# A change to a kernel

A Trainium2 kernel in Tile. Each change is traced through the code before it is run; then its result is given, and at the end why.

## The inputs

From the reference program:

~~~python
D_MODEL = 1024
BATCH = 1
SEQ = 256
DEPTH = 1
HEAD_DIM = 64
D_MIX = D_MODEL
MOBA_HEADS = (D_MIX // 2) // HEAD_DIM
NSA_HEADS = (D_MIX // 2) // HEAD_DIM
NSA_KV_GROUPS = 2
MOBA_BLOCK = 256
MOBA_TOPK = 3
MOBA_QCHUNK = 32
NSA_CMP_LEN = 32
NSA_CMP_STRIDE = 16
NSA_CMP_HIDDEN = 256
NSA_SLC_BLOCK = 64
NSA_SLC_TOPN = 16
NSA_WINDOW = 512
NSA_QCHUNK = 64
NSA_N_GATES = 3
REL_BUCKETS = 32
REL_MAX_EXACT = REL_BUCKETS // 2
REL_MAX_DIST = 128
N_BIAS_HEADS = MOBA_HEADS + NSA_HEADS
D_FF = 2816
RMS_EPS = 1e-6
PROJ_SIZES = (MOBA_HEADS * HEAD_DIM,) * 3 + (NSA_HEADS * HEAD_DIM,) + (NSA_KV_GROUPS * HEAD_DIM,) * 6 + (NSA_HEADS * NSA_N_GATES,)
D_IN_PROJ = sum(PROJ_SIZES)
PROJ_SPLITS = tuple(int(s) for s in np.cumsum(PROJ_SIZES)[:-1])
MIX_WIDTH = D_MODEL
PLE_DIM = 256
DA_WIDTH = MIX_WIDTH // 2
DA_HEADS = 4
DA_V_DIM = DA_WIDTH // DA_HEADS
DA_HEAD_DIM = DA_V_DIM // 2
ROT_DIM = DA_HEAD_DIM // 4
ROPE_THETA = 500000.0
Q_BLOCK = 128
HG_HEADS = 4
CHUNK = 64
def setup_inputs(seed=0):
    out = dict(first_inputs(seed))
    for name, value in second_inputs(seed + 1).items():
        if name != "x":
            out[name + "_2"] = value
    return out
def setup_inputs(seed=0):
    import zlib
    import numpy as np
    out = dict(_drawn_inputs(seed))
    spreads = {}
    factors = {'cmp_pos_k': 3.38,
     'lam_q1_2': 6.765,
     'lam_k1_2': 5.739,
     'lam_q2_2': 174.272,
     'hg_lb_gamma_2': 3.766,
     'hg_norm_g_2': 2.847,
     'ffn_conv_b_2': 6.377,
     'norm_ple_g_2': 21.254,
     'lam_k2_2': 64.0,
     'da_subln_g_2': 3.359,
     'norm_ffn_g_2': 2.862}
    for name, (base, spread) in spreads.items():
        noise = np.random.default_rng([zlib.crc32(name.encode()), seed]).standard_normal(out[name].shape)
        drawn = base * np.exp(spread * noise) if base else spread * noise
        out[name] = jnp.asarray(drawn.astype(out[name].dtype))
    for name, factor in factors.items():
        out[name] = (out[name] * factor).astype(out[name].dtype)
    return out
~~~

## The kernel

This version passes the check below. Parts that the changes do not touch are left out, as marked.

~~~python
import math
import numpy as np
import concourse.bacc as bacc
import concourse.bass as bass
import concourse.tile as tile
from concourse import mybir
from concourse.bass_utils import run_bass_kernel_spmd
F32 = mybir.dt.float32
F32R = mybir.dt.float32r
I32 = mybir.dt.int32
U8 = mybir.dt.uint8
AF = mybir.ActivationFunctionType
ALU = mybir.AluOpType
AX = mybir.AxisListType
PSUM = bass.MemoryType.PSUM
DRAM = bass.MemoryType.DRAM
P = 128
S = 256
D = 1024
KD = D // P
DFF = 2816
KF = DFF // P
NEG = -1e30
# ... lines 24 to 30 stand in the diff
NG, NS, NT, NO = 4, 2, 1, 1
RM = 33
LEVELS = (1, 2, 4, 8, 16, 32, 64)
GAINS = ["norm_ffn1", "norm_mix", "norm_ffn2", "norm_final", "norm_mix_g_2", "norm_ffn_g_2", "norm_ple_g_2",
         "final_norm_g_2"]
C_GAIN = 0
C_CW = C_GAIN + 8 * len(GAINS)
C_CB = C_CW + 3 * KF
C_GAMMA = C_CB + KF
C_POS = C_GAMMA + 16
C_END = C_POS + 32
R_LAM = 0
R_SUB = 256
R_HGN = 384
R_FREQ = 512
R_END = 520
def _pieces(w):
    k, n = w.shape
    return np.ascontiguousarray(w.reshape(k // P, P, n // 256, 256).transpose(1, 2, 0, 3)).reshape(P, -1)
def _kt(w):
    k, n = w.shape
    return np.ascontiguousarray(w.reshape(k // P, P, n).transpose(1, 0, 2)).reshape(P, -1)
def _col(v):
    return np.asarray(v).reshape(-1, P).T
def _bucket(d):
    n = np.maximum(d, 0)
    nf = np.maximum(n, 1).astype(np.float32)
    large = 16 + (np.log(nf / np.float32(16)) / np.float32(math.log(8.0)) * np.float32(16)).astype(np.int32)
    return np.where(n < 16, n, np.minimum(large, 31))
def _onehot(d):
    r = np.where(d >= 0, _bucket(d), 32)
    return (np.arange(33)[:, None] == r[None, :]).astype(np.float32)
def _constants():
    ident = np.eye(P, dtype=np.float32)
# ... lines 65 to 72 left out
    vmask = ((rgn[:, None] % 32) // 16 == np.arange(P)[None, :] // 64).astype(np.float32)
    return {
        "c_ident": np.concatenate([ident, vmask], 1),
# ... lines 76 to 78 left out
def _layout(inp):
# ... lines 80 to 84 left out
    for n in ("w_ffn1_gate", "w_ffn1_up", "w_ffn1_down", "w_ffn2_gate", "w_ffn2_up", "w_ffn2_down",
              "w_ffn_gate_2", "w_ffn_up_2", "w_ffn_down_2", "w_in_2", "w_out_2", "w_ple_2", "w_ple_gate_2",
              "cmp_w1_k", "cmp_w1_v"):
        a[n] = _pieces(one(n))
    w = one("w_in")
    qb = w[:, 1536:2048].reshape(D, 2, 4, 64).transpose(0, 2, 1, 3).reshape(D, 512)
    a["w_in"] = _pieces(np.concatenate(
        [w[:, 2048:2304], w[:, 2304:2432], w[:, 2560:2688], w[:, 2432:2560], w[:, 2688:2816], qb, w[:, :1536]], 1))
    a["w_in_g"] = _kt(w[:, 2816:2840])
    wo = one("w_out")
    a["w_out"] = _pieces(np.concatenate(
# ... lines 96 to 100 left out
    cols.append(one("ffn_conv_w_2").reshape(3, KF, P).transpose(2, 1, 0).reshape(P, -1))
    cols.append(_col(one("ffn_conv_b_2")))
    cols.append(g["hg_lb_gamma_2"].reshape(2, 2, 4, P).transpose(3, 0, 1, 2).reshape(P, 16))
    for n in ("cmp_pos_k", "cmp_pos_v"):
        cols.append(one(n).reshape(16, P).T)
    a["cols"] = np.concatenate(cols, 1)
    freq = np.float32(500000.0) ** (-np.arange(8, dtype=np.float32) / np.float32(8))
    a["rows"] = np.concatenate([one(n) for n in ("lam_q1_2", "lam_k1_2", "lam_q2_2", "lam_k2_2", "da_subln_g_2",
# ... lines 109 to 112 left out
class Net:
    def __init__(self, tc, I, out, tap=None):
        self.tc, self.nc, self.I, self.out = tc, tc.nc, I, out
        self.tap = tap or (lambda name, ap: None)
        self.npiece = 0
        self.lanes = {}
        self.busy = False
        self.share = SHARE[0]
    def weave(self, lane, *gens):
        self.lanes.setdefault(lane, [1, []])[1].extend(gens)
    def tick(self):
        for lane in self.lanes.values():
            lane[0] -= 1
            if lane[0] <= 0 and lane[1]:
                self.advance(lane)
    def advance(self, lane):
        while lane[1]:
            w = next(lane[1][0], None)
            if w is not None:
                lane[0] = w
                return
            lane[1].pop(0)
    def finish(self, *names):
        for n in names:
            while self.lanes[n][1]:
                self.advance(self.lanes[n])
    def t2(self, name, dt=F32, cols=512):
        return self.p_t2.tile([P, cols], dt, tag="t2", name=name)
# ... lines 141 to 144 left out
    def pa(self, name, tag="s"):
        bufs = {"s": NS, "t": NT, "o": NO}[tag]
        return self.p_ps.tile([P, 512], F32, tag=tag, name=name, bufs=bufs)
    def piece(self, name, off, n=2048, parts=1):
# ... lines 149 to 155 left out
        def split(a, b):
            nc.scalar.copy(hi[:, a:b], raw[:, a:b])
# ... lines 158 to 178 left out
    def gemm_b(self, W, X, name, kt=KD, mid=None):
        ps = self.pg(name)
        for k in range(kt):
            if k == 5 and mid:
                next(mid)
            for m in range(2):
                self.mm3(ps[:, m * S:(m + 1) * S], W, X, m * P, k, k, k == 0 and m == 0, k == kt - 1 and m == 1)
            self.tick()
        return ps
    def gemm_a(self, W, X, name, kt=KD):
# ... lines 189 to 192 left out
        for k in range(kt):
            for tt in range(2):
                o = ps[:, tt * S:(tt + 1) * S]
                ts = slice(tt * P, (tt + 1) * P)
# ... lines 197 to 199 left out
            self.tick()
# ... lines 201 to 214 left out
    def sq_add(self, acc, xpair):
# ... lines 216 to 218 left out
        if acc is None:
# ... lines 220 to 223 left out
    def sum_col(self, acc):
        pn = self.pa("pn", "t")
        acc = acc if isinstance(acc, list) else [acc]
# ... lines 227 to 243 left out
    def bcast_ps(self, rc):
        nc = self.nc
        pb = self.pa("pb", "t")
        dg = self.p_w.tile([P, 2, P], F32, tag="dg", name="dg", bufs=1)
        nc.vector.tensor_mul(dg, self.ident[:, None, :].to_broadcast([P, 2, P]),
                             rc[:, :, None].to_broadcast([P, 2, P]))
        nc.tensor.matmul(pb[:, 0:S], lhsT=self.ones, rhs=dg.rearrange("p a b -> p (a b)"), start=True, stop=True)
        return pb
    def bcast(self, rc, name):
# ... lines 253 to 255 left out
        nc.scalar.copy(rb.rearrange("p (a b) -> p a b", a=2), pb[:, None, 0:S].to_broadcast([P, 2, S]))
        return rb
    def norm(self, acc):
        rc = self.rsqrt(self.mean_col(acc(), "ms"), 2, "rc")
        yield
        yield rc, self.bcast(rc, "rb")
# ... lines 262 to 273 left out
    def setup_late(self):
# ... lines 275 to 279 left out
        self.ident, self.vmask = cid[:, 0:P], cid[:, P:256]
    def setup_rest(self):
# ... lines 282 to 284 left out
        self.rows = p.tile([P, R_END], F32, name="rows")
        ld(out=self.rows, in_=bass.AP(tensor=I["rows"].tensor, offset=I["rows"].offset, ap=[[0, P], [1, R_END]]))
        self.level = p.tile([P, len(LEVELS), 2, P], U8, name="level")
        self.w2 = p.tile([P, 2, 2, 64], F32, name="w2")
        ld(out=self.w2, in_=I["cmp_w2"].rearrange("p (e j c) -> p e j c", e=2, j=2))
        self.wg = p.tile([P, KD * 24], F32, name="wg")
        ld(out=self.wg, in_=I["w_in_g"])
    def setup_bias(self):
# ... lines 293 to 305 left out
        ps = self.pa("pbias")
# ... lines 307 to 310 left out
        for i in range(2):
            ps = self.pa("pbias")
# ... lines 313 to 317 left out
    def load_bias(self, pair):
        t = self.t2("toep")
        d = self.d1
        self.nc.sync.dma_start(out=t.rearrange("p (h c) -> p h c", h=2), in_=bass.AP(
            tensor=d.tensor, offset=d.offset + pair * 1024, ap=[[1, P], [512, 2], [1, S]]))
        return t
    def setup_rope(self):
# ... lines 325 to 331 left out
        for tt in range(2):
            nc.vector.tensor_scalar_mul(ang[:, tt * 8:(tt + 1) * 8], self.rows[:, R_FREQ:R_FREQ + 8], pf[:, tt:tt + 1])
# ... lines 334 to 338 left out
        for shift in (0.25, 0.0):
# ... lines 340 to 353 left out
            self.rope.append(s)
    def setup_small(self):
# ... lines 356 to 358 left out
        lam = self.rows[:, R_LAM:R_LAM + 256].rearrange("p (a b c) -> p a b c", a=2, b=2)
# ... lines 360 to 388 left out
        nc.vector.tensor_scalar_mul(self.subg, self.rows[:, R_SUB:R_SUB + P], 1.0 - (0.8 - 0.6))
    def ffn(self, X, stat, wg, wu, wd, alpha, done, conv=False, first=None, aside=None):
# ... lines 391 to 395 left out
        def finish(c, pg, pu):
# ... lines 397 to 401 left out
            nc.scalar.activation(sg, t, AF.Gelu if conv else AF.Silu)
# ... lines 403 to 407 left out
            nc.scalar.copy(a, h)
            nc.gpsimd.tensor_sub(b, h, a.bitcast(F32))
            hh.append(a.rearrange("p (k t) -> p k t", k=2))
            hl.append(b.rearrange("p (k t) -> p k t", k=2))
        wait = []
        for c in range(KF // 2):
# ... lines 414 to 416 left out
            for k in range(KD):
                if c * KD + k == late:
                    next(stat)
                if c * KD + k == late + LATE:
                    rb = next(stat)[1]
# ... lines 422 to 427 left out
            if rb is None:
                wait.append((c, pg, pu))
# ... lines 430 to 433 left out
        for mp in range(4):
# ... lines 435 to 443 left out
            done(mp, ps, alpha)
    def conv(self, a, c):
        nc = self.nc
        o = self.t2("fc")
        for m in range(2):
# ... lines 449 to 451 left out
            nc.scalar.activation(om, am, AF.Identity, bias=self.cols[:, C_CB + j:C_CB + j + 1], scale=w(1))
# ... lines 453 to 457 left out
    def residual(self, gain):
        nc = self.nc
        def done(mp, ps, alpha):
            if mp == 0:
                done.X, done.acc = self.next_in(), None
            xp = self.x[:, 2 * mp:2 * mp + 2, :]
            xf = xp.rearrange("p a b -> p (a b)")
            if alpha == 1.0:
                nc.vector.tensor_add(xf, ps, xf)
            else:
                nc.vector.scalar_tensor_tensor(xf, in0=ps, scalar=alpha, in1=xf, op0=ALU.mult, op1=ALU.add)
            for j in range(2):
                self.put_in(done.X, 2 * mp + j, xp[:, j, :], gain)
            done.acc = self.sq_add(done.acc, xf)
        return done
    def out_proj(self, name, O, order, done, need=None):
        for r in range(2):
            js = (2 * r, 2 * r + 1)
            pcs = [self.wide(name, j) for j in js]
            pss = [self.pg("pout") for _ in js]
            head, tail = (order[:6], order[6:]) if r == 0 else ([], order)
            def step(k, W, ps, start, stop):
                if need:
                    need(k)
                for m in range(2):
                    self.mm3(ps[:, m * S:(m + 1) * S], W, O[k // 2], m * P, k, k % 2, start and m == 0, stop and m == 1)
                self.tick()
            for n, k in enumerate(head):
                for W, ps in zip(pcs, pss):
                    step(k, W, ps, n == 0, False)
            for j, W, ps in zip(js, pcs, pss):
                for n, k in enumerate(tail):
                    step(k, W, ps, not head and n == 0, n == len(tail) - 1)
                done(j, ps, 1.0)
    def split(self, dst, src):
        self.nc.scalar.copy(dst[0], src)
        self.nc.vector.tensor_sub(dst[1], src, dst[0].bitcast(F32))
# ... lines 495 to 501 stand in the diff
        nc.tensor.matmul(s[:, P:384], lhsT=q[:, P:S], rhs=k[:, 0:S], start=True, stop=True)
        lg = self.p_w.tile([P, 384], F32, tag="lg", name="lg", bufs=2)
        e = self.p_w.tile([P, 384], F32, tag="ee", name="ee", bufs=3)
        nm = self.small(2, "nm")
        den = self.small(2, "den")
        rng = (slice(0, P), slice(P, 384))
        for i, (sl, bs) in enumerate(zip(rng, (bias[:, P:S], bias[:, 0:S]))):
            nc.vector.tensor_tensor_reduce(lg[:, sl], s[:, sl], bs, op0=ALU.add, op1=ALU.min, scale=-1.0,
                                           scalar=1e20, accum_out=nm[:, i:i + 1])
            nc.scalar.activation(e[:, sl], lg[:, sl], AF.Exp, bias=nm[:, i:i + 1], scale=-1.0,
                                 accum_out=den[:, i:i + 1])
        nc.vector.reciprocal(den, den)
        for i, sl in enumerate(rng):
            if gate is None:
                nc.vector.tensor_scalar_mul(e[:, sl], e[:, sl], den[:, i:i + 1])
# ... lines 517 to 528 stand in the diff
        nc.tensor.matmul(po[:, P:S], lhsT=v1, rhs=pt[:, S:384], start=False, stop=stop)
    def evac_b(self, ps, rb, name):
        t = self.t2(name)
        self.nc.vector.tensor_mul(t, ps, rb)
        return t.rearrange("p (a b) -> p a b", a=2)
    def evac_q(self, ps, rb, name):
        t = self.t2(name)
        self.nc.vector.scalar_tensor_tensor(
            self.view(t, P - 1, [P, 4], [-1, P]), in0=ps.rearrange("p (a b) -> p a b", a=4), scalar=0.125,
            in1=rb.rearrange("p (a b) -> p a b", a=4), op0=ALU.mult, op1=ALU.mult)
        return t.rearrange("p (a b) -> p a b", a=2)
    def evac_a(self, ps, rc, name):
        t = self.t2(name)
        for tt in range(2):
            self.nc.scalar.mul(t[:, tt * S:(tt + 1) * S], ps[:, tt * S:(tt + 1) * S], rc[:, tt:tt + 1])
        return t.rearrange("p (a b) -> p a b", a=2)
    def blocks(self, ps, e, rb, pos):
        nc = self.nc
        c2 = self.t2("c2")
        c3 = c2.rearrange("p (g t) -> p g t", g=2)
        src = ps[:, e * S:(e + 1) * S]
        for g in range(2):
            r = slice(g * 64, g * 64 + 64)
            nc.vector.tensor_mul(c3[0:64, g, :], src[r, :], rb[r, 0:S])
            nc.vector.tensor_mul(c3[64:P, g, 0:S - 1], src[r, 1:S], rb[r, 1:S])
        bt = self.t2("cb")
        nc.gpsimd.memset(bt, 0.0)
        b4 = bt.rearrange("p (i g n) -> p i g n", i=16, g=2)
        nc.vector.tensor_add(b4[:, :, :, 0:15], self.view(c2, 0, [2, 16], [S, 2], [16, 15]),
                             self.view(self.cols, pos, [1, 16], [0, 2], [0, 15]))
        bh = [self.t2("cbh", F32R).rearrange("p (i c) -> p i c", c=64) for _ in range(2)]
        for h in range(2):
            src = bt[:, h * 256:(h + 1) * 256].rearrange("p (i c) -> p i c", c=32)
# ... lines 562 to 568 stand in the diff
            wh, wl = self.piece(w1, h * 2048)
            for i in range(8):
                n = h * 8 + i
                one = lambda st, sp: nc.tensor.matmul(ph[0:64, 0:S], lhsT=bh[h][:, i, :], rhs=wh[:, i, :], start=st,
                                                      stop=sp)
                two = lambda: nc.tensor.matmul(ph[0:32, 0:S], lhsT=bh[h][:, i, 0:32], rhs=wl[:, i, :], start=False,
                                               stop=False)
                if n < 15:
                    one(n == 0, False)
                    two()
# ... lines 579 to 592 stand in the diff
        pc = self.gemm_b(self.wide("w_in", 0), X, "pkc")
        pk = self.gemm_b(self.wide("w_in", 1), X, "pks", mid=stat)
        rc, rb = next(stat)
        bk = self.blocks(pc, 0, rb, C_POS)
        bv = self.blocks(pc, 1, rb, C_POS + 16)
        kT = self.evac_b(pk, rb, "ksw")
        pv = self.gemm_a(self.wide("w_in", 2), X, "pvs")
        V = self.evac_a(pv, rc, "vsw")
        gh = self.p_w.tile([P, KD, 24], F32R, tag="gh", name="gh", bufs=1)
        gl = self.p_w.tile([P, KD, 24], F32R, tag="gl", name="gl", bufs=1)
        g3 = self.wg.rearrange("p (k c) -> p k c", c=24)
        nc.scalar.copy(gh, g3)
        nc.vector.tensor_sub(gl, g3, gh.bitcast(F32))
        pgt = self.pa("pgt")
        for k in range(KD):
            for n, (w, x) in enumerate(((gh, X[0]), (gh, X[1]), (gl, X[0]))):
                nc.tensor.matmul(pgt[0:24, 0:S], lhsT=w[:, k, :], rhs=x[:, k, :], start=k == 0 and n == 0,
                                 stop=k == KD - 1 and n == 2)
        gt = self.t2("gt")
# ... lines 612 to 683 stand in the diff
        for tt in range(2):
            for a in range(8):
                nc.sync.dma_start(
# ... lines 687 to 692 stand in the diff
                nc.tensor.matmul(s[:, tt * P + r * 32:tt * P + r * 32 + 32], lhsT=qb[r][:, tt * P:(tt + 1) * P],
                                 rhs=kbd, start=True, stop=True)
        lg = self.t2("clg")[:, 0:S]
        l3 = lg.rearrange("p (h n) -> p h n", n=16)
        nc.vector.tensor_add(lg, s[:, 0:S], bias.rearrange("p a b -> p (a b)"))
        m = self.small(16, "cm")
        nc.vector.tensor_reduce(m, l3, axis=AX.X, op=ALU.max)
        nc.vector.tensor_scalar_max(m, m, -1e29)
        nc.vector.tensor_sub(l3, l3, m[:, :, None].to_broadcast([P, 16, 16]))
        nc.scalar.activation(lg, lg, AF.Exp)
        den = self.small(16, "cden")
        nc.vector.tensor_reduce(den, l3, axis=AX.X, op=ALU.add)
        nc.vector.tensor_scalar_max(den, den, 1e-30)
        nc.vector.reciprocal(den, den)
        gv = gates.rearrange("p t (g r b) -> p t r g b", g=2, r=4)
        d4 = den.rearrange("p (t r g) -> p t r g", t=2, r=4)
# ... lines 709 to 720 stand in the diff
        sig = {}
        for d, ps in enumerate((ps_f, ps_b)):
            z = self.t2("hz")
            nc.vector.tensor_mul(z, ps, rb)
            for sg in (1, -1):
                t = self.t2("hs")
                nc.scalar.activation(t, z, AF.Sigmoid, scale=float(sg))
                sig[d, sg] = t.rearrange("p (a b) -> p a b", a=2)
        out = [None] * 2
        heads = [self.hgrn_head(q, sig, j, i, out) for i in range(2)]
        return out, heads
    def hgrn_head(self, q, sig, j, i, out):
        nc = self.nc
        if True:
            h = 2 * j + i
            F, K, Q = self.t2("hf"), self.t2("hk"), self.t2("hqq")
            for d in range(2):
                sl = slice(d * S, (d + 1) * S)
                nc.vector.tensor_scalar(F[:, sl], sig[d, 1][:, i, :], scalar1=self.oml[:, d, h:h + 1],
                                        scalar2=self.lb[:, d, h:h + 1], op0=ALU.mult, op1=ALU.add)
                nc.scalar.mul(K[:, sl], sig[d, -1][:, i, :], self.oml[:, d, h:h + 1])
            kd = self.t2("hkd")[:, 0:S]
            nc.gpsimd.tensor_add(kd, K[:, 0:S], K[:, S:512])
            f3 = F.rearrange("p (d t) -> p d t", d=2)
            nc.vector.tensor_mul(Q.rearrange("p (d t) -> p d t", d=2), f3,
                                 q[:, i, :][:, None, :].to_broadcast([P, 2, S]))
            A = self.t2("hA")
            a3 = A.rearrange("p (s t) -> p s t", s=2)
            ad = self.view(A, 0, [384, 2], [1, P])
            yield W_HD
            pd = self.pa("hd_ps")
            for tt in range(2):
                ts = slice(tt * P, (tt + 1) * P)
                nc.tensor.matmul(pd[:, ts], lhsT=kd[:, ts], rhs=q[:, i, ts], start=True, stop=True)
            nc.vector.tensor_mul(ad, pd[:, 0:S].rearrange("p (a b) -> p a b", a=2),
                                 self.ident[:, None, :].to_broadcast([P, 2, P]))
            T = F
            for li, L in enumerate(LEVELS):
# ... lines 759 to 763 left out
                nc.scalar.copy(kc.rearrange("p (a b c) -> p a b c", b=2, c=L), kv)
                yield W_HL
                pl = self.pa("hl_ps")
# ... lines 767 to 778 left out
            yield W_HX
            px = self.pa("hx_ps")
            nc.tensor.matmul(px[:, 0:P], lhsT=K[:, 0:P], rhs=Q[:, P:S], start=True, stop=True)
            nc.tensor.matmul(px[:, P:S], lhsT=K[:, S + P:512], rhs=Q[:, S:S + P], start=True, stop=True)
            nc.scalar.copy(self.view(A, P, [P, 2], [1, P]), px[:, 0:S].rearrange("p (a b) -> p a b", a=2))
            out[i] = a3
            yield 1
    @staticmethod
# ... lines 787 to 789 left out
    def rope_in(self, t):
# ... lines 791 to 793 left out
        cos, sin = (self.rope[i][:, :, None, :].to_broadcast([P, 2, 4, 8]) for i in range(2))
# ... lines 795 to 801 left out
    def heads_t(self, t, scale, name):
        nc = self.nc
        pt = self.pa("ht_ps", "t")
        for i in range(2):
            for tt in range(2):
                nc.tensor.transpose(pt[:, i * S + tt * P:i * S + tt * P + P], t[:, tt, i * P:(i + 1) * P], self.ident)
        r = self.t2(name)
        if scale == 1.0:
            nc.scalar.copy(r, pt)
        else:
            nc.scalar.mul(r, pt, scale)
        return r.rearrange("p (a b) -> p a b", a=2)
    def head_norm(self, po, scale, name):
        nc = self.nc
        sq = self.t2("hnsq")
        nc.scalar.activation(sq, po, AF.Square)
# ... lines 818 to 823 left out
        nc.vector.tensor_mul(o3, po.rearrange("p (h c) -> p h c", h=4), rs[:, :, None].to_broadcast([P, 4, P]))
        if scale is not None:
            nc.vector.tensor_mul(o3, o3, scale)
        return o
    def to_out(self, o, dst):
        nc = self.nc
        pt = self.pa("ot_ps", "t")
        for i in range(2):
            for tt in range(2):
                c = tt * S + i * P
                nc.tensor.transpose(pt[:, i * S + tt * P:i * S + tt * P + P], o[:, c:c + P], self.ident)
        self.split(dst, pt.rearrange("p (a b) -> p a b", a=2))
    def mixer2(self, X, stat, done):
# ... lines 837 to 839 left out
        O = [None] * 4
        def to_out(i, o):
            O[i] = tuple(self.t2(n, F32R).rearrange("p (a b) -> p a b", a=2) for n in ("oh", "ol"))
            self.to_out(o, O[i])
        A = []
        for j in range(2):
            pq = self.gemm_b(piece(6 + j), X, "phq")
            pf = self.gemm_b(piece(8 + j), X, "phf", mid=None if j else stat)
            if j == 0:
                rc, rb = next(stat)
            pb = self.gemm_b(piece(10 + j), X, "phb")
            a, heads = self.hgrn(pq, pf, pb, j, rb)
            A.append(a)
            for n, h in enumerate(heads):
                self.weave(f"h{n % NL}", h)
        gn = self.rows[:, None, R_HGN:R_HGN + P].to_broadcast([P, 4, P])
        sub = self.subg[:, None, :].to_broadcast([P, 4, P])
        hgo = [None] * 2
        def diff(j):
            q = self.evac_a(self.gemm_a(piece(j), X, "pda"), rc, "da")
            self.rope_in(q)
            k = self.evac_a(self.gemm_a(piece(2 + j), X, "pda"), rc, "da")
            self.rope_in(k)
            q = self.heads_t(q, 0.125, "daT")
            dv = self.evac_a(self.gemm_a(piece(4 + j), X, "pdv"), rc, "dv")
            k = self.heads_t(k, 1.0, "daT")
            self.weave("d", self.diff_pair(q, k, dv, sub, lambda o: to_out(j, o)))
        def values(j):
            hv = self.evac_a(self.gemm_a(piece(12 + j), X, "phv"), rc, "hv")
            self.weave("v", self.hgrn_out(A[j], hv, hgo, j))
        def gate(j):
            pg = self.gemm_a(piece(14 + j), X, "phg")
            sg = self.t2("hg")
            for tt in range(2):
                nc.scalar.activation(sg[:, tt * S:(tt + 1) * S], pg[:, tt * S:(tt + 1) * S], AF.Silu,
                                     scale=rc[:, tt:tt + 1])
            s4 = sg.rearrange("p (q c) -> p q c", c=P)
            nc.gpsimd.tensor_mul(s4, s4, gn)
            def chain():
                while hgo[j] is None:
                    yield 1
                nc.vector.tensor_mul(sg, sg, hgo[j])
                yield W_D[4]
                to_out(2 + j, sg)
            self.weave("g", chain())
        for f, j in ORDER2:
            {"d": diff, "v": values, "g": gate}[f](j)
        def need(k):
            while O[k // 2] is None:
                self.tick()
        self.out_proj("w_out_2", O, OUT2, done, need)
    def hgrn_out(self, A, hv, hgo, j):
# ... lines 892 to 897 stand in the diff
                for st in range(2):
# ... lines 899 to 904 stand in the diff
        self.busy = True
        po = self.pa("po", "o")
        prev = None
        for i, tt in ((0, 0), (0, 1), (1, 0), (1, 1), (2, 0)):
            head = None
            if i < 2:
                head = self.diff_head(q[:, i, tt * P:(tt + 1) * P], k[:, i, :],
                                      [dv[:, st, i * P:(i + 1) * P] for st in range(2)],
                                      po[:, tt * S + i * P:tt * S + i * P + P])
                next(head)
                yield W_D[0]
            if prev:
                next(prev)
                yield W_D[1]
                next(prev, None)
# ... lines 920 to 927 stand in the diff
        nc = self.nc
        nm, den = self.small(2, "dnm"), self.small(2, "dden")
        e = self.t2("de")
        for m in range(2):
            r = slice(m * 64, m * 64 + 64)
            s = self.pa("sd_ps")
            nc.tensor.matmul(s[:, 0:S], lhsT=q[r, :], rhs=k[r, :], start=True, stop=True)
            nc.vector.tensor_reduce(nm[:, m:m + 1], s[:, 0:S], axis=AX.X, op=ALU.max, negate=True)
            nc.scalar.activation(e[:, m * S:(m + 1) * S], s[:, 0:S], AF.Exp, bias=nm[:, m:m + 1],
                                 accum_out=den[:, m:m + 1])
        nc.vector.reciprocal(den, den)
        nc.vector.tensor_mul(den[:, 1:2], den[:, 1:2], self.nlam)
        w = e[:, 0:S]
        nc.vector.tensor_scalar_mul(w, w, den[:, 0:1])
        nc.vector.scalar_tensor_tensor(w, in0=e[:, S:512], scalar=den[:, 1:2], in1=w, op0=ALU.mult, op1=ALU.add)
        yield
        pt = self.pa("dt_ps", "t")
        for i in range(2):
            nc.tensor.transpose(pt[:, i * P:(i + 1) * P], w[:, i * P:(i + 1) * P], self.ident)
        wt = self.p_w.tile([P, S], F32, tag="kc", name="dwt", bufs=4)
        nc.vector.tensor_copy(wt, pt[:, 0:S])
        yield
        for i in range(2):
            nc.tensor.matmul(po, lhsT=wt[:, i * P:(i + 1) * P], rhs=v[i], start=i == 0, stop=i == 1)
    def build(self, stop=None):
        nc, tc = self.nc, self.tc
        from contextlib import ExitStack
        with ExitStack() as es:
            pool = lambda name, bufs, **kw: es.enter_context(tc.tile_pool(name=name, bufs=bufs, **kw))
            self.p_c = pool("const", 1)
            self.p_raw = pool("raw", 3)
            self.p_hi = pool("hi", 4)
            self.p_lo = pool("lo", 4)
            self.p_x = pool("x", 1)
# ... lines 962 to 967 left out
            X = self.next_in()
            G, U = (self.piece(n, 0, parts=0) for n in ("w_ffn1_gate", "w_ffn1_up"))
            for k0, n in ((0, 1), (1, 1), (2, 2), (4, 2), (6, 2)):
                c = slice(k0 * S, (k0 + n) * S)
# ... lines 972 to 989 left out
            self.tap("x1", self.x)
            r2 = self.residual("norm_ffn2")
            self.mixer1(r1.X, self.norm(lambda: r1.acc), r2)
            self.tap("x2", self.x)
# ... lines 994 to 997 left out
            self.tap("x4", self.x)
# ... lines 999 to 1001 left out
            self.tap("x5", self.x)
            self.ple(r5.X, self.norm(lambda: r5.acc))
    def residual_final(self):
        nc = self.nc
        def done(mp, ps, alpha):
            if mp == 0:
                done.X, done.acc, done.accg = self.next_in(), None, None
# ... lines 1009 to 1013 left out
            for j in range(2):
                nc.scalar.mul(xg[:, 2 * mp + j, :], xp[:, j * S:(j + 1) * S], self.gain("norm_final", 2 * mp + j))
                self.put_in(done.X, 2 * mp + j, xg[:, 2 * mp + j, :], "norm_mix_g_2")
            done.acc = self.sq_add(done.acc, xp)
            done.accg = self.sq_add(done.accg, xg[:, 2 * mp:2 * mp + 2, :].rearrange("p a b -> p (a b)"))
        def stat():
            r1 = self.rsqrt(self.mean_col(done.acc, "ms1"), 2, "r1")
            pn = self.sum_col(done.accg)
# ... lines 1022 to 1028 left out
            yield
# ... lines 1030 to 1034 left out
            yield rc, rb
        return done, stat
    def load_p(self):
        nc = self.nc
        pt = self.p_raw.tile([P, 512], F32, tag="raw", name="pT")
        nc.sync.dma_start(out=pt, in_=self.I["pT"])
        ph, pl = (self.p_w.tile([P, 512], F32R, tag=n, name=n, bufs=1) for n in ("ph", "pl"))
        nc.scalar.copy(ph, pt)
        nc.vector.tensor_sub(pl, pt, ph.bitcast(F32))
        self.Pm = (ph.rearrange("p (k t) -> p k t", k=2), pl.rearrange("p (k t) -> p k t", k=2))
    def ple(self, X, stat):
# ... lines 1046 to 1049 left out
        for j in range(4):
# ... lines 1051 to 1053 left out
            nc.scalar.copy(t, ps)
            pw.append(t)
        acc, rb, xg = None, None, []
        for j in range(4):
# ... lines 1058 to 1066 left out
            if rb is None:
                rb = next(stat)[1]
            t, g, sq = self.t2("pgs"), self.t2("pxg"), self.t2("psq")
            for m in range(2):
                sl = slice(m * S, (m + 1) * S)
# ... lines 1072 to 1080 left out
            xg.append(g)
            if j < 3:
                if acc is not None:
# ... lines 1084 to 1088 left out
        nc.scalar.copy(rb.rearrange("p (a b) -> p a b", a=2), pb[:, None, 0:S].to_broadcast([P, 2, S]))
        nc.gpsimd.tensor_mul(xg[3], xg[3], rb)
        for j in range(4):
            for m in range(2 if j < 3 else 1):
                n = 1 if j < 3 else 2
                sl = slice(m * S, (m + n) * S)
# ... lines 1095 to 1109 left out
~~~

## The check

Each version is built for the chip and then run in the instruction-level simulator with its race detector on. The run must end, and the outputs must be finite and agree with the reference within bounds. A version can fail by a data race, a semaphore race, a deadlock, NaN or inf, wrong values, a read of memory that it has not written, or a refusal by the build. The simulator fills memory that was never written with NaN and refuses most reads of bytes that still belong to an earlier tile. Tile gives a tile its slot at its first write; tiles of one tag take their slots in the order in which the code first writes them, while other ready work may be reordered; a deadlock over slots is found when the kernel is built. The race detector takes semaphore waits and drains, with what follows from them, as order. Queue order serves between TensorE's matmuls and transposes, except in the row-tile case below; on another engine it does not order a compute instruction's write after an earlier compute instruction's read, whatever the distance. It also counts as data races, when nothing orders them, two engines on one PSUM bank and 32-partition quadrant, reads included; two matmuls from different row tiles of one tiling mode into one bank and quadrant; and two Pool instructions in which different Q7 cores both read or both write the same 16 partitions, the cores being counted from each operand's start partition. A wait on an engine's compute instruction covers its earlier compute instructions. Most reads of SBUF or PSUM bytes last written under another tensor's name are refused, padding included.

## Change 1, to the kernel above

~~~diff
--- before.py
+++ after.py
@@ -24,7 +24,9 @@
 EPS = 1e-6
 LATE = 3
 NL, W_HD, W_HL, W_HX = 2, 3, 5, 2
-W_D = 2, 2, 1, 5, 2
+W_C = 3, 1, 6
+W_M = 1, 1, 1
+W_D = 1, 2, 1, 5, 4
 ORDER2 = [("d", 0), ("v", 0), ("v", 1), ("d", 1), ("g", 0), ("g", 1)]
 OUT2 = [0, 1, 4, 5, 6, 7, 2, 3]
 SHARE = [5, 5, 5]
@@ -495,7 +497,7 @@
     def split_q(self, dst, i, po):
         v = [d[:, i, :].rearrange("p (a b) -> p a b", a=2) for d in dst]
         self.split(v, self.view(po, P - 1, [P, 2], [-1, P]))
-    def attn_map(self, q, k, bias, gate=None):
+    def attn_map(self, q, k, bias, gate, pv):
         nc = self.nc
         s = self.pa("s_ps")
         nc.tensor.matmul(s[:, 0:P], lhsT=q[:, 0:P], rhs=k[:, 0:P], start=True, stop=True)
@@ -517,12 +519,33 @@
             else:
                 nc.vector.tensor_scalar(e[:, sl], e[:, sl], scalar1=den[:, i:i + 1], scalar2=gate(i), op0=ALU.mult,
                                         op1=ALU.mult)
+        yield
         pt = self.pa("pt_ps", "t")
         for i in range(3):
             nc.tensor.transpose(pt[:, i * P:(i + 1) * P], e[:, i * P:(i + 1) * P], self.ident)
         r = self.p_w.tile([P, 384], F32, tag="pt", name="pt", bufs=3)
         nc.vector.tensor_copy(r, pt[:, 0:384])
-        return r
+        yield
+        pv(r)
+    def pipeline(self, chains, waits):
+        prev = None
+        for c in chains:
+            if isinstance(c, int):
+                yield c
+                continue
+            next(c)
+            yield waits[0]
+            if prev:
+                yield from self.rest(prev, waits)
+            prev = c
+        yield from self.rest(prev, waits)
+    @staticmethod
+    def rest(c, waits):
+        next(c)
+        yield waits[1]
+        next(c, None)
+        if waits[2]:
+            yield waits[2]
     def pv(self, po, v0, v1, pt, start, stop):
         nc = self.nc
         nc.tensor.matmul(po[:, 0:S], lhsT=v0, rhs=pt[:, 0:S], start=start, stop=False)
@@ -562,7 +585,7 @@
             nc.scalar.copy(bh[h][:, :, 0:32], src)
             nc.vector.tensor_sub(bh[h][:, :, 32:64], src, bh[h][:, :, 0:32].bitcast(F32))
         return bh
-    def compress(self, bh, w1):
+    def compress(self, bh, w1, use):
         nc = self.nc
         ph = self.pa("ph")
         for h in range(2):
@@ -579,14 +602,19 @@
                 else:
                     two()
                     one(False, True)
-        t = self.t2("ch")
-        nc.scalar.copy(t[0:32, 0:S], ph[32:64, 0:S])
-        nc.vector.tensor_add(t[0:32, 0:S], ph[0:32, 0:S], t[0:32, 0:S])
-        nc.scalar.activation(t[0:32, 0:S], t[0:32, 0:S], AF.Silu)
-        pt = self.pa("pct", "t")
-        for j in range(2):
-            nc.tensor.transpose(pt[:, j * 32:(j + 1) * 32], t[0:32, j * P:(j + 1) * P], self.ident[0:32, 0:32])
-        return pt
+                if i % 3 == 2:
+                    self.tick()
+        def chain():
+            t = self.t2("ch")
+            nc.scalar.copy(t[0:32, 0:S], ph[32:64, 0:S])
+            nc.vector.tensor_add(t[0:32, 0:S], ph[0:32, 0:S], t[0:32, 0:S])
+            nc.scalar.activation(t[0:32, 0:S], t[0:32, 0:S], AF.Silu)
+            yield W_C[0]
+            pt = self.pa("pct", "t")
+            for j in range(2):
+                nc.tensor.transpose(pt[:, j * 32:(j + 1) * 32], t[0:32, j * P:(j + 1) * P], self.ident[0:32, 0:32])
+            yield from use(pt)
+        self.weave("c", chain())
     def mixer1(self, X, stat, done):
         nc = self.nc
         self.share = SHARE[1]
@@ -612,72 +640,103 @@
         nc.vector.tensor_mul(self.view(gt, P - 1, [P, 2], [-1, P])[0:24], pgt[0:24, 0:S].rearrange("p (a b) -> p a b", a=2),
                              rb[0:24, 0:S].rearrange("p (a b) -> p a b", a=2))
         nc.scalar.activation(gt[0:24, 0:S], gt[0:24, 0:S], AF.Sigmoid)
-        pt = self.pa("pgtt", "t")
-        for tt in range(2):
-            nc.tensor.transpose(pt[:, tt * 24:tt * 24 + 24], gt[0:24, tt * P:(tt + 1) * P], self.ident[0:24, 0:24])
         gates = self.p_w.tile([P, 2, 24], F32, tag="gates", name="gates", bufs=1)
-        nc.vector.tensor_copy(gates, pt[:, 0:48].rearrange("p (a b) -> p a b", a=2))
+        def gate_chain():
+            yield W_C[0]
+            pt = self.pa("pgtt", "t")
+            for tt in range(2):
+                nc.tensor.transpose(pt[:, tt * 24:tt * 24 + 24], gt[0:24, tt * P:(tt + 1) * P], self.ident[0:24, 0:24])
+            nc.vector.tensor_copy(gates, pt[:, 0:48].rearrange("p (a b) -> p a b", a=2))
+        self.weave("c", gate_chain())
         qb = []
         for j in range(2):
             t = self.evac_q(self.gemm_b(self.wide("w_in", 3 + j), X, "pqb"), rb, "qb")
             qb += [t[:, 0, :], t[:, 1, :]]
-        hk = self.compress(bk, "cmp_w1_k")
-        h1 = self.t2("h1k")[:, 0:64].rearrange("p (j c) -> p j c", j=2)
-        nc.vector.tensor_copy(h1, hk[:, 0:64].rearrange("p (j c) -> p j c", j=2))
-        pk = self.pa("pkcmp", "t")
-        for j in range(2):
-            nc.tensor.matmul(pk[0:64, 0:32], lhsT=self.w2[:, 0, j, :], rhs=h1[:, j, :], start=j == 0, stop=j == 1)
         kbd = self.small(32, "kbd")
-        nc.vector.memset(kbd, 0.0)
-        nc.vector.tensor_copy(kbd[0:64, 0:16], pk[0:64, 0:16])
-        nc.vector.tensor_copy(kbd[64:P, 16:32], pk[0:64, 16:32])
-        hv = self.compress(bv, "cmp_w1_v")
-        h4 = self.t2("h1v").rearrange("p (j r c) -> p j r c", j=2, r=8)[:, :, 0:4, :]
-        nc.vector.tensor_copy(h4, hv[:, 0:64].rearrange("p (j c) -> p j c", j=2)[:, :, None, :].to_broadcast(
-            [P, 2, 4, 32]))
-        pvc = self.pa("pvcmp", "t")
-        for j in range(2):
-            nc.tensor.matmul(pvc[:, 0:64], lhsT=h4[:, j].rearrange("p r c -> p (r c)"), rhs=self.w2[:, 1, j, :],
-                             start=j == 0, stop=j == 1)
         vbd = self.p_w.tile([P, 2, 64], F32, tag="vbd", name="vbd", bufs=1)
-        nc.vector.tensor_mul(vbd, pvc[:, None, 0:64].to_broadcast([P, 2, 64]),
-                             self.vmask.rearrange("p (a b) -> p a b", a=2))
-        pcT = self.cmp_weights(qb, kbd, gates)
+        pcT = []
+        def keys(hk):
+            h1 = self.t2("h1k")[:, 0:64].rearrange("p (j c) -> p j c", j=2)
+            nc.vector.tensor_copy(h1, hk[:, 0:64].rearrange("p (j c) -> p j c", j=2))
+            yield W_C[1]
+            pk = self.pa("pkcmp", "t")
+            for j in range(2):
+                nc.tensor.matmul(pk[0:64, 0:32], lhsT=self.w2[:, 0, j, :], rhs=h1[:, j, :], start=j == 0, stop=j == 1)
+            nc.vector.memset(kbd, 0.0)
+            nc.vector.tensor_copy(kbd[0:64, 0:16], pk[0:64, 0:16])
+            nc.vector.tensor_copy(kbd[64:P, 16:32], pk[0:64, 16:32])
+        def values(hv):
+            h4 = self.t2("h1v").rearrange("p (j r c) -> p j r c", j=2, r=8)[:, :, 0:4, :]
+            nc.vector.tensor_copy(h4, hv[:, 0:64].rearrange("p (j c) -> p j c", j=2)[:, :, None, :].to_broadcast(
+                [P, 2, 4, 32]))
+            yield W_C[1]
+            pvc = self.pa("pvcmp", "t")
+            for j in range(2):
+                nc.tensor.matmul(pvc[:, 0:64], lhsT=h4[:, j].rearrange("p r c -> p (r c)"), rhs=self.w2[:, 1, j, :],
+                                 start=j == 0, stop=j == 1)
+            nc.vector.tensor_mul(vbd, pvc[:, None, 0:64].to_broadcast([P, 2, 64]),
+                                 self.vmask.rearrange("p (a b) -> p a b", a=2))
+        self.compress(bk, "cmp_w1_k", keys)
+        self.weave("c", self.cmp_weights(qb, kbd, gates, pcT))
+        self.compress(bv, "cmp_w1_v", values)
+        self.weave("c", iter((1,)))
         O = [(self.t2("oh", F32R).rearrange("p (a b) -> p a b", a=2), self.t2("ol", F32R).rearrange(
             "p (a b) -> p a b", a=2)) for _ in range(4)]
-        self.tap("gates", gates)
-        for r in range(4):
-            bias = self.load_bias(4 + r)
-            po = self.pa("po", "o")
-            nc.tensor.matmul(po[:, 0:S], lhsT=vbd[32 * r:32 * r + 32].rearrange("p a b -> p (a b)"),
-                             rhs=pcT[32 * r:32 * r + 32, :], start=True, stop=False)
-            for g in range(2):
-                rows = slice(g * 64, g * 64 + 64)
-                for br in range(2):
-                    c = (g * 4 + r) * 3 + 1 + br
-                    m = self.attn_map(qb[r][rows, :], kT[rows, br, :], bias[:, g * S:(g + 1) * S],
-                                      lambda i: gates[:, i, c:c + 1])
-                    vc = slice(br * P + g * 64, br * P + g * 64 + 64)
-                    self.pv(po[rows, :], V[:, 0, vc], V[:, 1, vc], m, False, br == 1)
-            o = O[2 + r // 2]
-            self.split_q(o, r % 2, po)
+        moba, ready, bias = [None] * 2, [0] * 4, []
+        def close(o, i, po):
+            self.split_q(O[o], i, po)
+            ready[o] += 1
+        def maps():
+            bias.append(self.load_bias(4))
+            for r in range(4):
+                bias.append(self.load_bias(5 + r if r < 3 else 0))
+                B, po = bias.pop(0), []
+                for g in range(2):
+                    for br in range(2):
+                        def pv(m, r=r, g=g, br=br, po=po):
+                            if not po:
+                                po.append(self.pa("po", "o"))
+                                nc.tensor.matmul(po[0][:, 0:S], lhsT=vbd[32 * r:32 * r + 32].rearrange("p a b -> p (a b)"),
+                                                 rhs=pcT[0][32 * r:32 * r + 32, :], start=True, stop=False)
+                            vc = slice(br * P + g * 64, br * P + g * 64 + 64)
+                            self.pv(po[0][g * 64:g * 64 + 64, :], V[:, 0, vc], V[:, 1, vc], m, False, br == 1)
+                            if g == 1 and br == 1:
+                                close(2 + r // 2, r % 2, po[0])
+                        rows = slice(g * 64, g * 64 + 64)
+                        c = (g * 4 + r) * 3 + 1 + br
+                        yield self.attn_map(qb[r][rows, :], kT[rows, br, :], B[:, g * S:(g + 1) * S],
+                                            lambda i, c=c: gates[:, i, c:c + 1], pv)
+                        while not pcT:
+                            yield 1
+            for j in range(2):
+                while moba[j] is None:
+                    yield 1
+                qa, ka, va = moba[j]
+                for i in range(2):
+                    if 2 * j + i < 3:
+                        bias.append(self.load_bias(2 * j + i + 1))
+                    B, po = bias.pop(0), []
+                    for h in range(2):
+                        def pv(m, i=i, h=h, j=j, po=po, va=va):
+                            if not po:
+                                po.append(self.pa("po", "o"))
+                            vc = slice(i * P + h * 64, i * P + h * 64 + 64)
+                            self.pv(po[0][h * 64:h * 64 + 64, :], va[:, 0, vc], va[:, 1, vc], m, True, True)
+                            if h == 1:
+                                close(j, i, po[0])
+                        rows = slice(h * 64, h * 64 + 64)
+                        yield self.attn_map(qa[rows, i, :], ka[rows, i, :], B[:, h * S:(h + 1) * S], None, pv)
+        self.weave("m", self.pipeline(maps(), W_M))
         for j in range(2):
             qa = self.evac_q(self.gemm_b(self.wide("w_in", 5 + j), X, "pqa"), rb, "qa")
             ka = self.evac_b(self.gemm_b(self.wide("w_in", 7 + j), X, "pka"), rb, "ka")
             va = self.evac_a(self.gemm_a(self.wide("w_in", 9 + j), X, "pva"), rc, "va")
-            for i in range(2):
-                bias = self.load_bias(2 * j + i)
-                po = self.pa("po", "o")
-                for h in range(2):
-                    rows = slice(h * 64, h * 64 + 64)
-                    m = self.attn_map(qa[rows, i, :], ka[rows, i, :], bias[:, h * S:(h + 1) * S])
-                    vc = slice(i * P + h * 64, i * P + h * 64 + 64)
-                    self.pv(po[rows, :], va[:, 0, vc], va[:, 1, vc], m, True, True)
-                self.split_q(O[j], i, po)
-        for i in range(4):
-            self.tap(f"o1_{i}", O[i][0].bitcast(F32))
-        self.out_proj("w_out", O, [4, 5, 6, 7, 0, 1, 2, 3], done)
-    def cmp_weights(self, qb, kbd, gates):
+            moba[j] = qa, ka, va
+        def need(k):
+            while ready[k // 2] < 2:
+                self.tick()
+        self.out_proj("w_out", O, [4, 5, 6, 7, 0, 1, 2, 3], done, need)
+    def cmp_weights(self, qb, kbd, gates, out):
         nc = self.nc
         bias = self.p_w.tile([P, 2, P], F32, tag="cbias", name="cbias", bufs=1)
         d = self.d3
@@ -687,6 +746,7 @@
                     out=bias[a * 16:(a + 1) * 16, tt, :].rearrange("p (h n) -> p h n", n=16),
                     in_=bass.AP(tensor=d.tensor, offset=d.offset + 10 - 8 * tt + a,
                                 ap=[[RM, 16], [16 * RM, 8], [1, 16]]))
+        yield 2
         s = self.pa("sc_ps")
         for tt in range(2):
             for r in range(4):
@@ -709,12 +769,13 @@
         for tt in range(2):
             nc.vector.tensor_mul(d4[:, tt], d4[:, tt], gv[:, tt, :, :, 0])
         nc.vector.tensor_mul(l3, l3, den[:, :, None].to_broadcast([P, 16, 16]))
+        yield W_C[2]
         pt = self.pa("pcw", "t")
         for tt in range(2):
             nc.tensor.transpose(pt[:, tt * P:(tt + 1) * P], lg[:, tt * P:(tt + 1) * P], self.ident)
         r = self.p_w.tile([P, S], F32, tag="pcT", name="pcT", bufs=1)
         nc.vector.tensor_copy(r, pt[:, 0:S])
-        return r
+        out.append(r)
     def hgrn(self, ps_q, ps_f, ps_b, j, rb):
         nc = self.nc
         q = self.evac_b(ps_q, rb, "hq")
@@ -892,6 +953,7 @@
         nc = self.nc
         while A[0] is None or A[1] is None or self.busy:
             yield 1
+        self.busy = True
         po = self.pa("po", "o")
         for tt in range(2):
             for i in range(2):
@@ -899,6 +961,8 @@
                     nc.tensor.matmul(po[:, tt * S + i * P:tt * S + i * P + P], lhsT=A[i][:, st, tt * P:(tt + 1) * P],
                                      rhs=hv[:, st, i * P:(i + 1) * P], start=st == 0, stop=st == 1)
         hgo[j] = self.head_norm(po, None, "hgo")
+        yield W_D[3]
+        self.busy = False
     def diff_pair(self, q, k, dv, sub, to_out):
         while self.busy:
             yield 1
@@ -920,8 +984,8 @@
                 yield W_D[2]
             prev = head
         o = self.head_norm(po, sub, "dao")
+        yield W_D[3]
         self.busy = False
-        yield W_D[3]
         to_out(o)
         yield 1
     def diff_head(self, q, k, v, po):
~~~

### Trace

1. The diff, hunk by hunk.
 - Constants: `W_C = 3, 1, 6`, `W_M = 1, 1, 1` and a new `W_D`. They are tick counts only.
 - `attn_map` gains `pv` and becomes a generator with two yields. It touches PSUM tags "s" and "t" and SBUF tags `lg`, `ee` and `pt`, besides the `small` tiles `nm` and `den`. `pipeline` and `rest` are new and hold one chain back.
 - `compress` gains `use` and ticks inside its loop. Its tail (`ch`, `pct`) becomes a chain on lane "c".
 - `mixer1`: the gate transposes move into `gate_chain`. `keys` writes `kbd` and `values` writes `vbd`, both on lane "c". `maps` runs on lane "m". `po` (tag "o", one slot) is opened inside `pv`. `ready` and `need` guard `out_proj`.
 - `cmp_weights` gets two yields and appends its result to the list `pcT`.
 - `hgrn_out` sets and clears `busy`. `diff_pair` clears it one yield later.

2. Lane mechanics. `weave` creates a lane as `[1, []]`. `tick` subtracts 1 from each lane and calls `advance` when the count is at or below 0 and the list is not empty. `advance` stores the yielded number. When a generator ends, it pops it and starts the next one in the same call. Lanes run in dictionary order. In `mixer1`, "c" is created by `gate_chain` and "m" later, so "c" is served first in a tick.

3. Are `gates` written before the first map reads them? `gate_chain` is woven before the two `gemm_b(self.wide("w_in", 3 + j), ...)` calls, which tick 8 times each. Tick 1 yields 3. Tick 4 does the transposes and `nc.vector.tensor_copy(gates, ...)`. The first map is built after both calls and after both `compress` calls. The 16 ticks close this.

4. Ticks during the compressions. `if i % 3 == 2` holds for i = 2 and 5, so there are 2 ticks per half and 4 per `compress`. Lane "c" is empty during the first `compress`. Its chain is then woven, with `cmp_weights` behind it. In `compress(bv, ...)`:
 - tick 1: the key chain writes `ch` and yields 3;
 - ticks 2 and 3 count down;
 - tick 4: `pct` is transposed, `keys` copies `h1` and yields `W_C[1]` = 1.
 The value chain is woven next, then `iter((1,))`, then lane "m". Lane "c" holds: key chain, `cmp_weights`, value chain, the one-item iterator.

5. Ticks in the first projections of the `for j in range(2)` loop, counted from T1. `qa` gives T1 to T8 and `ka` gives T9 to T16.
 - T1, "c": `keys` writes `kbd` and ends. `cmp_weights` issues its bias DMAs and yields 2. T1, "m": two biases are loaded, the first chain (r=0, g=0, br=0) runs to its first yield, and `pipeline` yields `waits[0]` = 1.
 - T2, "m": `while not pcT: yield 1`.
 - T3, "c": `sc_ps`, the softmax, then `yield W_C[2]` = 6. "m" goes on polling at each tick.
 - T9, "c": the `pcw` transposes run, `nc.vector.tensor_copy(r, pt[:, 0:S])`, `out.append(r)`. `cmp_weights` ends and the value chain starts in the same `advance`: it writes `ch` and executes `yield W_C[0]` = 3.
 - T9, "m": `pcT` is not empty, so the second chain is yielded. Its first stage runs and `pipeline` yields 1.

6. Does the guard on `pcT` also cover `vbd`? The first `pv` contains `lhsT=vbd[32 * r:32 * r + 32].rearrange("p a b -> p (a b)")`. The only writer of `vbd` is at the end of `values`: `nc.vector.tensor_mul(vbd, pvc[:, None, 0:64].to_broadcast([P, 2, 64]), ...)`. Continuing:
 - T10, "m": `yield from self.rest(prev, waits)` calls `next(c)` on the first chain, which does the transposes and the copy into `pt`. It yields `waits[1]` = 1. "c" counts 3 to 2.
 - T11, "c": count 1, nothing runs. "m": `next(c, None)` resumes after the second yield of `attn_map` and calls `pv(r)`. `po` is opened and the matmul reads `vbd[0:32]` and `pcT[0][0:32]`.
 - T12, "c": count 0, `pct` is transposed, `values` writes `h4` and yields 1.
 - T13, "c": `pvc` is computed and `vbd` gets its first write.
 The read is emitted at T11 and the first write at T13. Dependencies follow the order of emission, so nothing here makes the T11 matmul wait for a write that does not yet exist.

7. Could the left-out lines shift this? `piece` and `wide` are not fully printed, and a tick in them would move absolute numbers. The distance does not rest on them. After lane "c" reaches the value chain it needs 3 + 1 = 4 ticks to write `vbd`. After `pcT` appears, "m", which polls every tick, needs 2 ticks to reach `pv`. Suppose instead that `cmp_weights` had finished before the value chain was woven. Then "m" starts at T1 and takes its second chain at T2, the transposes at T3 and `pv` at T4, while "c" runs at T1 and T4 and writes `vbd` at T5. The read still comes first. The value chain cannot be woven earlier, since `self.weave("c", chain())` stands at the end of `compress(bv, ...)`, just before lane "m" is woven.

8. Is `vbd` written anywhere before, under that name? It is allocated with `self.p_w.tile([P, 2, 64], F32, tag="vbd", name="vbd", bufs=1)`, and no memset touches it. A tile gets its slot at its first write, so at T11 it has none. The earlier `mixer1` wrote `vbd` in straight order before the loop over r. The suspicion stands.

9. The other operands of that matmul. `pcT[0]` was written at T9, so it is fine. `kbd` is written at T1 and read by `cmp_weights` at T3, also fine.

10. The single "o" slot. The `pv` calls run in chain order, and each `po` ends with `close`, whose `split_q` reads it before the next `self.pa("po", "o")`. That is closed for `mixer1`. In the second mixer, `hgrn_out` and `diff_pair` wait on `self.busy`, and both write and read their `po` before clearing it.

11. The single "t" slot. In `attn_map`, `gate_chain`, `keys`, `values` and `cmp_weights` the reader of the tile follows with no yield between. In `compress`, `use(pt)` reads `pct` before its first yield. Closed.

12. `need` in `out_proj` ticks until `ready[k // 2]` is 2. `maps` closes O[2] and O[3] with r = 0 to 3, and O[0] and O[1] with the MoBA pairs, two each. `moba[j]` is set before `out_proj`, so the loop ends. The slot count of `t2` is left out, so longer lifetimes there cannot be added up.

13. Weighing. The certain fault is that the first `pv` reads `vbd` two ticks before its first write. It is fixed by emission order, so it occurs on every schedule and is met while the kernel is traced or at that read. It should appear as a read of memory never written. If the bytes were read anyway, NaN would follow, but the unwritten read comes first. A `t2` slot deadlock is only possible and ranks below it.

Verdict before the run: it reads memory that it has not written, or goes out of bounds (chance of passing: 4 in 100).

### Result

The version read memory that it had not written, or went out of bounds.

~~~text
RuntimeError: Attempt to read data for sbuf tensor vbd_2675 (id: 273) accessed memory that's uninitialized
~~~

## Trying a fix

Step 6 found this: `vbd_2675` is the `vbd` that the first `pv` reads at T11, before `values` writes it at T13. The guard must wait for both operands; lane "c" always appends the `cmp_weights` result first, so `pcT[0]` keeps its meaning. Id 273 is the tensor's.

~~~diff
--- before.py
+++ after.py
@@ -677,4 +677,5 @@
             nc.vector.tensor_mul(vbd, pvc[:, None, 0:64].to_broadcast([P, 2, 64]),
                                  self.vmask.rearrange("p (a b) -> p a b", a=2))
+            pcT.append(vbd)
         self.compress(bk, "cmp_w1_k", keys)
         self.weave("c", self.cmp_weights(qb, kbd, gates, pcT))
@@ -707,5 +708,5 @@
                         yield self.attn_map(qb[r][rows, :], kT[rows, br, :], B[:, g * S:(g + 1) * S],
                                             lambda i, c=c: gates[:, i, c:c + 1], pv)
-                        while not pcT:
+                        while len(pcT) < 2:
                             yield 1
             for j in range(2):
~~~

The list reaches length 2 only after the `vbd` write is emitted, so every `pv` follows it; by the trace's count the first moves from T11 to T15. Lane "c" needs nothing from lane "m", so polling ends. The failing version got past the build to a simulated read, which speaks against a slot deadlock. The shift lengthens some `t2` lifetimes, whose slot count is not printed, and a later fault could still be hidden. Chance of passing: 88 in 100.

The patched version passed the check.

The run confirms that the longer guard removes the unwritten read and that no slot deadlock or further fault in the check was hidden behind it; the patched version was not run on a chip. The patch cures the fault. By the trace's count, the second chain's first stage moves from T9 to T13. The lanes and the order of the chains stay as the change made them.

## Why change 1 failed

The deciding rule is in the check's text and in the code: a matmul's read of unwritten bytes is refused, and Tile by itself adds no dependency on a write emitted later. Before the change, `vbd` was written in straight-line code ahead of `for r in range(4)`, so program order protected the read. A chip would multiply leftover SBUF bytes into the output, as the code's order shows; not run.

The trace in hindsight. The forecast was right, and by the real cause. Steps 5 and 6 decided it, and on the printed lines their tick counts hold. Step 7's other case also holds, with the read at T4 and the write at T5; it allowed for ticks in the left-out lines of `piece` and `wide` without resting on them. The result settles step 8's suspicion that nothing else writes `vbd` beforehand. Step 12 left the `t2` slots open, and step 13 called a deadlock there merely possible; the patched version shows none.

To carry over. When straight-line code is split into generators on separate lanes, list each tile that a deferred consumer reads and check that a guard or the order of emission puts every producer first; here the guard had to cover `vbd` as well as `pcT`, while `gates` needed none. Count the ticks from the guard opening to the read, and to the last write.
